# A change to a kernel

A Trainium2 kernel in Tile for eight cores. Each change is traced through the code before it is run; then its result is given, and at the end why.

## The inputs

From the reference program:

~~~python
D_MODEL = 1024
BATCH = 1
SEQ = 512
DEPTH = 1
N_MEM = 256
CHUNK = 128
A_GROUPS = 8
A_WIDTH = 1024
A_GROUP_DIM = A_WIDTH // A_GROUPS
B_HEADS = 10
B_WIDTH = 1280
B_HEAD_DIM = B_WIDTH // B_HEADS
CONV_WIDTH = 4
LRU_C = 8.0
C_HEADS = 4
C_HEAD_DIM = 256
C_WIDTH = C_HEADS * C_HEAD_DIM
N_BRANCH = 3
IN_WIDTH = 2 * A_WIDTH + 2 * B_WIDTH + C_WIDTH + N_BRANCH * D_MODEL
SPLIT_POINTS = (A_WIDTH, 2 * A_WIDTH, 2 * A_WIDTH + B_WIDTH, 2 * A_WIDTH + 2 * B_WIDTH,
                2 * A_WIDTH + 2 * B_WIDTH + C_WIDTH)
N_GROUPS = 4
EXPERTS_PER_GROUP = 4
N_EXPERTS = N_GROUPS * EXPERTS_PER_GROUP
TOP_K = 2
D_EXPERT = 256
ALPHA = (2 * DEPTH) ** 0.25
BETA = (8 * DEPTH) ** -0.25
LN_EPS = 1e-5
kernel_name = "hybrid_gmlp_rglru_memattn_hmoe_deepnorm"
_first_inputs = setup_float32
_narrow_inputs = setup_float32
~~~

The reference program's inputs, by name, type and shape, before any split over the cores:

~~~text
x: bfloat16 [1, 512, 1024]
mem: bfloat16 [1, 256, 1024]
ln_in_g: bfloat16 [1024]
ln_in_b: bfloat16 [1024]
ln_mem_g: bfloat16 [1024]
ln_mem_b: bfloat16 [1024]
w_in: bfloat16 [1, 1024, 8704]
b_in: bfloat16 [1, 8704]
ln_v_g: bfloat16 [1, 1024]
ln_v_b: bfloat16 [1, 1024]
w_s: bfloat16 [1, 8, 128, 128]
b_s: bfloat16 [1, 8, 128]
conv_w: bfloat16 [1, 4, 1280]
conv_b: bfloat16 [1, 1280]
w_a: bfloat16 [1, 10, 128, 128]
b_a: bfloat16 [1, 1280]
w_x: bfloat16 [1, 10, 128, 128]
b_x: bfloat16 [1, 1280]
lam: bfloat16 [1, 1280]
w_kv: bfloat16 [1, 1024, 2048]
p_a: bfloat16 [1, 1024, 1024]
p_b: bfloat16 [1, 1280, 1024]
p_c: bfloat16 [1, 1024, 1024]
w_o: bfloat16 [1, 1024, 1024]
b_o: bfloat16 [1, 1024]
ln1_g: bfloat16 [1, 1024]
ln1_b: bfloat16 [1, 1024]
w_rg: bfloat16 [1, 1024, 4]
b_rg: bfloat16 [1, 4]
w_re: bfloat16 [1, 1024, 16]
b_re: bfloat16 [1, 16]
w_up: bfloat16 [1, 16, 1024, 512]
w_down: bfloat16 [1, 16, 256, 1024]
ln2_g: bfloat16 [1, 1024]
ln2_b: bfloat16 [1, 1024]
~~~

## The kernel

This version passes the check below. Parts that the changes do not touch are left out, as marked.

~~~python
import numpy as np
import ml_dtypes
from contextlib import ExitStack
import concourse.bass as bass
from concourse import mybir
C8 = ("core_a", "core_b", "hbm")
AF = mybir.ActivationFunctionType
ALU = mybir.AluOpType
AX = mybir.AxisListType
BF = mybir.dt.bfloat16
F32 = mybir.dt.float32
ALPHA = 2.0 ** 0.25
EPS = 1e-5
BIG = 1.0e30
def input_shard_spec():
    return {
        "x": (None, C8, None),
        "mem": (None, C8, None),
        "w_s": (None, C8, None, None),
        "b_s": (None, C8, None),
        "ln_v_g": (None, C8),
        "ln_v_b": (None, C8),
# ... lines 23 to 63 left out
def kernel(tc, ins, outs):
# ... lines 65 to 68 left out
    t_pair = nc.inline_tensor(pair_np, name="tpair")
    t_core = nc.inline_tensor(core_np, name="tcore")
    psp = nc.sync.partition_id()
    ppe = nc.tensor.partition_id()
    V, S, T, G = nc.vector, nc.scalar, nc.tensor, nc.gpsimd
    ET = mybir.EngineType
    SYNC = mybir.DependencyInfo(mybir.DependencyClass.Sync, mybir.DependencyReason.DATA)
    def after(late, early):
        tc.add_manual_dep(late.ins, early.ins.name, SYNC, reason="issue order")
    with ExitStack() as es:
        W = es.enter_context(tc.sbuf_pool(name="w", bufs=1))
        PS = es.enter_context(tc.psum_pool(name="ps", bufs=1))
        def tl(shape, dt, name):
            return W.tile(shape, dt, name=name)
        def mm(name, shape=None, dt=F32):
            return PS.tile(shape or [128, 512], dt, name=name, tag="mm", bufs=6)
        def trp(name, shape, dt=BF):
            return PS.tile(shape, dt, name=name, tag="tr", bufs=2)
# ... lines 87 to 90 left out
        ctab = tl([128, 340], BF, "ctab")
# ... lines 92 to 97 left out
        w_q, w_v, w_xb = wB[:, :, 0:256], wB[:, :, 256:384], wB[:, :, 384:512]
        w_u, w_g, w_gX, w_xX = [tl([128, 8, 128], BF, n) for n in ("w_u", "w_g", "w_gX", "w_xX")]
# ... lines 100 to 108 left out
        bo2 = tl([2, 1024], BF, "bo2")
        row1 = tl([128, 2, 256], BF, "row1")
        row2 = tl([128, 2, 256], BF, "row2")
        pairt = tl([128, 128], F32, "pairt")
        pair8 = tl([128, 128], F32, "pair8")
        row3 = tl([128, 2, 128], BF, "row3")
        wr = tl([128, 8, 20], BF, "wr")
# ... lines 116 to 128 left out
        def halves(t):
            return t[:].rearrange("p a b -> p (a b)").rearrange("p (h r f) -> p h r f", h=2, r=8)
        x1_r, fin_r = halves(ob_r), oc_r
        rx = oa_r[:].rearrange("p a b -> p (a b)").rearrange("p (t f) -> p t f", t=4)
        cc = es.enter_context(tc.collective(
            replica_groups=[list(range(8))],
            shared_outs=[xTh[0][:, 1:9, :], xTh[1][:, 1:9, :], vst_r[:], sc_r[:], oc_r[:], oa_r[:], ob_r[:],
                         obx_r[:], y_r[:], g_r[:]],
            sems=20))
        es.enter_context(tc.manual_schedule(engines={ET.SP, ET.PE, ET.Pool, ET.DVE, ET.Activation}))
        nsem = [0]
        def bcast(dst, src, **kw):
            s = cc.sems[nsem[0]]
            nsem[0] += 1
            inc = cc.remote_dma_broadcast_einops(dst, src, remote_sem=s, **kw)
            trig = cc.last_trigger
            cc.wait_inc(s, inc, acquire=[dst])
            return trig
        AG = dict(repeat="R p f -> S p R f")
        AGR = dict(repeat="R (a b) f -> S (R a) b f", sizes={"b": 8})
        gate_dep = []
        bulk_q = []
        def ld(o, i, eng=None):
            d = (eng or nc.sync).dma_start(out=o, in_=i)
            if eng is None:
                for g in gate_dep:
                    after(d, g)
                gate_dep.clear()
            return d
        def bulk(o, i, depth=3):
            d = ld(o, i)
            if len(bulk_q) >= depth:
                after(d, bulk_q[-depth])
            bulk_q.append(d)
        def wload(t, off, n=128):
            bulk(t[:, :, :], w_in[:, bass.ds(off, n)].rearrange("(k p) n -> p k n", p=128))
        def wkv(t, off):
            bulk(t, ins["w_kv"][0][:, bass.ds(off, 256)].rearrange("(k p) n -> p k n", p=128))
        def vec(nm):
            a = ins[nm][:] if len(ins[nm].shape) == 1 else ins[nm][0]
            return a.rearrange("(n p) -> n p", p=128)
        dmy = tl([128, 2], F32, "dmy")
        epsc = tl([128, 2], F32, "epsc")
        V.memset(epsc[:, 0:1], EPS)
        V.memset(epsc[:, 1:2], EPS / (ALPHA * ALPHA))
        ld(xin[0:64, :], ins["x"][0])
        ld(xin[64:96, :], ins["mem"][0], nc.scalar)
        ld(stat[:], t_stat[:, :], nc.scalar)
        for i, nm in enumerate(["ln_in_g", "ln_in_b", "ln_mem_g", "ln_mem_b"]):
            ld(rowsL[8 * i:8 * i + 8, :], vec(nm), nc.scalar if i < 2 else nc.gpsimd)
        S.activation(dmy[:], epsc[:], AF.Sqrt)
        wload(w_xX, (psp // 4) * 128 + 3072)
        wload(w_xb, psp * 128 + 2048)
        wload(w_v, psp * 128 + 1024)
        ld(ctab[:], t_core[bass.ds(psp * 128, 128), :])
        for i, nm in enumerate(["b_a", "b_x", "lam"]):
            ld(rows3[10 * i:10 * i + 10, :], vec(nm))
        ld(rows1[0:68, :], vec("b_in"))
        ld(rows1[68:108, :], ins["conv_w"][0].rearrange("k (n p) -> (k n) p", p=128))
        ld(rows1[108:118, :], vec("conv_b"))
        ld(brow[:, 0:128], ins["b_in"][:, bass.ds(psp * 128 + 1024, 128)])
        ld(brow[:, 128:256], ins["b_s"][0])
        ld(brow[:, 256:384], ins["ln_v_g"][:, :])
        ld(brow[:, 384:512], ins["ln_v_b"][:, :])
        ld(wsr[:], ins["w_s"][0, 0])
        x1z = tl([128, 8, 32], BF, "x1z")
        G.memset(x1z[:], 0.0)
        ones = tl([1, 128], BF, "ones")
        G.memset(ones[:], 1.0)
        dums = tl([128, 512], BF, "dums")
        G.memset(dums[:], 0.0)
        zer = tl([128, 128], F32, "zer")
        G.memset(zer[:], 0.0)
        for h in range(2):
            V.memset(xTh[h][:, 0, :], 0.0)
        xb = tl([128, 516], BF, "xb")
        V.memset(xb[:, 0:3], 0.0)
        def warm(n, name, pool=None):
            dp_ = (pool or trp)(name, [128, 512], F32)
            for _ in range(n):
                T.matmul(dp_[:], lhsT=ident, rhs=dums[:], start=True, stop=True)
        def rstd_of(var, n, name, scale=1.0, eps=0):
            sd = tl([128, 4], F32, name + "_sd")
            rs = tl([128, 4], F32, name + "_rs")
            w = var.shape[-1]
            S.activation(sd[0:n, 0:w], var, AF.Sqrt, bias=epsc[0:n, eps:eps + 1], scale=scale)
            V.reciprocal(out=rs[0:n, 0:w], in_=sd[0:n, 0:w])
            return rs
        st0 = tl([96, 2, 6], F32, "st0")
        for c in range(2):
            V.bn_stats(out=st0[:, c, :], in_=xin[:, 512 * c:512 * (c + 1)])
        mv0 = tl([96, 2], F32, "mv0")
        V.bn_aggr(out=mv0[:], in_=st0[:].rearrange("p a b -> p (a b)"))
        rs0 = rstd_of(mv0[:, 1:2], 96, "ln0")
        pid_ps = trp("pid_ps", [128, 64], F32)
        T.matmul(pid_ps[:], lhsT=dums[:, 0:128], rhs=dums[:, bass.ds(ppe * 8, 64)], start=True, stop=True)
        cpL = trp("cpL", [128, 32])
        T.transpose(cpL[:], rowsL[:], ident[0:32, 0:32])
        colL = tl([128, 32], F32, "colL")
        S.copy(out=colL[:], in_=cpL[:])
        xhat = tl([96, 1024], BF, "xhat")
        xs = [tl([128, 4, 96], BF, "xs%d" % i) for i in range(2)]
        xps = [mm("xps%d" % i, [128, 2, 96], BF) for i in range(4)]
        for h in range(2):
            V.tensor_scalar(out=xhat[:, 512 * h:512 * h + 512], in0=xin[:, 512 * h:512 * h + 512],
                            scalar1=mv0[:, 0:1], scalar2=rs0[0:96, 0:1], op0=ALU.subtract, op1=ALU.mult)
            for j in range(4):
                k = 4 * h + j
                T.transpose(xps[k // 2][:, k % 2, :], xhat[:, 128 * k:128 * (k + 1)], ident[0:96, 0:96])
        for h in range(2):
            for j in range(4):
                k = 4 * h + j
                for (a, b, o) in ((0, 64, 0), (64, 96, 16)):
                    g_, b_ = colL[:, o + k:o + k + 1], colL[:, o + 8 + k:o + 9 + k]
                    src = xps[k // 2][:, k % 2, a:b]
                    if j < 2:
                        V.tensor_scalar(out=xs[h][:, j, a:b], in0=src, scalar1=g_, scalar2=b_,
                                        op0=ALU.mult, op1=ALU.add)
                    else:
                        xgate = S.activation(xs[h][:, j, a:b], src, AF.Identity, bias=b_, scale=g_)
        for h in range(2):
            bcast(xTh[h][:, 1:9, :], xs[h][:].rearrange("p k t -> p (k t)"), **AG)
        gate_dep.append(xgate)
        wload(w_gX, (psp // 4) * 128 + 4352)
        wload(w_g, psp * 128 + 3328)
        for i, (nm, off) in enumerate((("w_a", psp), ("w_x", psp), ("w_a", psp // 4 + 8), ("w_x", psp // 4 + 8))):
            ld(wax[:, i, :], ins[nm][0, bass.ds(off, 1), :, :].rearrange("o p n -> (o p) n"))
        wload(w_u, psp * 128)
        wkv(w_k, (psp % 4) * 256)
        wload(w_q, (psp % 4) * 256 + 4608, 256)
        wkv(w_vv, (psp % 4) * 256 + 1024)
        for i in range(3):
            wload(w_m[i], psp * 128 + 5632 + 1024 * i)
        bulk(p_a[:], ins["p_a"][0].rearrange("(p k) n -> p k n", p=128))
        bulk(p_c[:], ins["p_c"][0].rearrange("(j p t) n -> p j t n", p=128, t=2))
        bulk(p_b[:, 0:8, :], ins["p_b"][0, 0:1024, :].rearrange("(p k) n -> p k n", p=128), 4)
        ld(p_b[:, 8:10, :], ins["p_b"][0, 1024:1280, :].rearrange("(k p) n -> p k n", p=128))
        wov = ins["w_o"][0].rearrange("(k p) n -> p k n", p=128)
        def wol(i):
            bulk(wo[:, 2 * i:2 * i + 2, :], wov[:, 2 * i:2 * i + 2, :])
        for c in range(2):
            ld(bo2[c:c + 1, :], ins["b_o"][:, :])
        wol(0)
        bulk(wo[:, 2:3, :], wov[:, 2:3, :])
        warm(9, "warm0")
        cps = trp("cps", [128, 26], F32)
        T.matmul(cps[:, 0:20], lhsT=rows1[:], rhs=ctab[0:118, 0:20], start=True, stop=True)
        T.matmul(cps[:, 20:26], lhsT=rows3[:], rhs=ctab[0:30, 20:26], start=True, stop=True)
        cols = tl([128, 26], F32, "cols")
        V.tensor_copy(out=cols[:], in_=cps[:])
# ... lines 279 to 282 left out
        V.tensor_scalar(out=hb[:, 0:4], in0=cols[:, 20:24], scalar1=0.5, scalar2=None, op0=ALU.mult)
        V.tensor_scalar(out=hb[:, 4:7], in0=cols[:, 7:10], scalar1=0.5, scalar2=None, op0=ALU.mult)
        spt = tl([128, 2], F32, "spt")
        S.activation(spt[:], cols[:, 24:26], AF.Softplus, scale=-1.0)
        S.activation(dmy[:], spt[:], AF.Gelu_apprx_tanh)
        V.tensor_scalar(out=hb[:, 8:10], in0=spt[:], scalar1=4.0, scalar2=None, op0=ALU.mult)
        V.tensor_scalar(out=hb[:, 10:12], in0=spt[:], scalar1=-4.0, scalar2=None, op0=ALU.mult)
        warm(4, "warm0b")
        xT4 = [t[:].rearrange("p r (k t) -> p r k t", k=4) for t in xTh]
        def xk(k, a=1, b=9):
            return xT4[k // 4][:, a:b, k % 4, 0:64]
        def xd(k, s, n):
            return xT4[k // 4][:, bass.ds(s, n), k % 4, 0:64]
# ... lines 296 to 320 left out
        def conv(E, src, o, n, cw, cb):
            d = xc[:, o:o + n]
            E.tensor_scalar(out=d, in0=src[:, 0:n], scalar1=cols[:, cw:cw + 1], scalar2=cb, op0=ALU.mult, op1=ALU.add)
            for k in range(1, 4):
                E.scalar_tensor_tensor(out=d, in0=src[:, k:k + n], scalar=cols[:, cw + k:cw + k + 1], in1=d,
                                       op0=ALU.mult, op1=ALU.add)
            E.tensor_copy(out=xcb[:, o:o + n], in_=d)
        V.tensor_scalar(out=xX[:, 0:3], in0=xX[:, 0:3], scalar1=ctab[:, 338:339], scalar2=None, op0=ALU.mult)
# ... lines 329 to 350 left out
        S.copy(out=vgb[:].rearrange("p a b -> p (a b)"), in_=vgp[:])
# ... lines 352 to 375 left out
        for c in range(4):
            V.bn_aggr(out=mvv[:, c, :], in_=vst4[:, c, :, :])
        gx = ti
        V.scalar_tensor_tensor(out=gx[:], in0=ti[:], scalar=1.0, in1=xc[:], op0=ALU.add, op1=ALU.mult)
        V.tensor_copy(out=kT[:].rearrange("p a b -> p (a b)"), in_=kps[:])
        rsv = rstd_of(mvv[:, :, 1:2].rearrange("p c o -> p (c o)"), 128, "lnv")
        S.activation(dmy[:], spt[:], AF.Exp)
        vn = tl([128, 4, 128], BF, "vn")
        for c in range(4):
            V.tensor_scalar(out=vn[:, c, :], in0=vg[:, c, :], scalar1=mvv[:, c, 0:1], scalar2=rsv[:, c:c + 1],
                            op0=ALU.subtract, op1=ALU.mult)
        V.tensor_mul(vn[:], vn[:], vgb[:, 0:1, :].broadcast_to((128, 4, 128)))
        V.tensor_add(vn[:], vn[:], vgb[:, 1:2, :].broadcast_to((128, 4, 128)))
        aa = tl([128, 640], F32, "aa")
        S.activation(aa[:, 512:640], tr[:, 512:640], AF.Exp, bias=hb[:, 11:12], scale=hb[:, 11:12])
        S.activation(aa[:, 0:512], tr[:, 0:512], AF.Exp, bias=hb[:, 10:11], scale=hb[:, 10:11])
        qT = tl([128, 2, 256], BF, "qT")
        qps = mm("qps")
        h4 = (ppe // 4) * 4 + 1
        for d in range(2):
# ... lines 396 to 399 left out
        a2 = tl([128, 640], F32, "a2")
        S.activation(a2[:], aa[:], AF.Square)
        S.activation(th[:, 512:640], tr[:, 512:640], AF.Tanh, bias=hb[:, 9:10], scale=hb[:, 9:10])
        S.activation(th[:, 0:512], tr[:, 0:512], AF.Tanh, bias=hb[:, 8:9], scale=hb[:, 8:9])
        for d in range(2):
            V.tensor_scalar(out=qT[:, d, :], in0=qps[:, 256 * d:256 * d + 256], scalar1=c_q[d], scalar2=None,
                            op0=ALU.add)
        vv = tl([128, 2, 2, 128], BF, "vv")
        vvp = mm("vvp")
        def vv_mm(mt):
            for k in range(8):
                T.matmul(vvp[:, 256 * mt:256 * mt + 256], lhsT=memT[:, k, 128 * mt:128 * mt + 128], rhs=w_vv[:, k, :],
                         start=(k == 0), stop=(k == 7))
        vv_mm(0)
        vv_mm(1)
        S.copy(out=vv[:], in_=vvp[:].rearrange("p (m d t) -> p m t d", m=2, t=2))
        sgp = mm("sgp")
        T.matmul(sgp[:].rearrange("p (c t) -> p c t", c=4), lhsT=ones[:],
                 rhs=brow[:, 128:256].unsqueeze(1).broadcast_to((1, 4, 128)), start=True, stop=False)
        for c in range(4):
            T.matmul(sgp[:, 128 * c:128 * c + 128], lhsT=vn[:, c, :], rhs=wT[:], start=False, stop=(c == 3))
        sps = mm("sps")
        for t in range(2):
            for d in range(2):
# ... lines 424 to 426 left out
        oag = V.tensor_mul(oa[:], sgp[:], uT[:])
        bcast(oa_r[:], oa[:], **AGR)
        acu = tl([128, 128], F32, "acu")
        mxs = tl([128, 2], F32, "mxs")
        V.reduce_max(out=mxs[:], in_=sps[:].rearrange("p (t m) -> p t m", t=2), axis=AX.X)
        V.tensor_scalar(out=mxs[:], in0=mxs[:], scalar1=-0.0625, scalar2=None, op0=ALU.mult)
        V.scalar_tensor_tensor(out=th[:], in0=a2[:], scalar=1.0, in1=th[:], op0=ALU.add, op1=ALU.mult)
        pe = tl([128, 2, 256], F32, "pe")
        ssum = tl([128, 2], F32, "ssum")
        for t in range(2):
            S.activation(pe[:, t, :], sps[:, 256 * t:256 * t + 256], AF.Exp, bias=mxs[:, t:t + 1], scale=0.0625,
                         accum_out=ssum[:, t:t + 1])
        S.activation(a2[:, 512:640], th[:, 512:640], AF.Sqrt, scale=0.25)
        S.activation(a2[:, 0:512], th[:, 0:512], AF.Sqrt, scale=0.25)
        V.tensor_tensor_scan(acu[:], aa[:, 512:640], zer[:], 1.0, op0=ALU.mult, op1=ALU.add)
        rsum = tl([128, 2], F32, "rsum")
        V.reciprocal(out=rsum[:], in_=ssum[:])
        pn = tl([128, 2, 256], BF, "pn")
        for t in range(2):
            V.tensor_scalar(out=pn[:, t, :], in0=pe[:, t, :], scalar1=rsum[:, t:t + 1], scalar2=None, op0=ALU.mult)
        mps_ = []
        def merge(i, mids={}):
            mp = mm("mp")
            for k in range(8):
                if k in mids:
                    mids[k]()
                T.matmul(mp[:], lhsT=w_m[i][:, k, :], rhs=xk(k), start=(k == 0), stop=(k == 7))
            mps_.append(mp)
        tm = [None] * 3
        def mact(i, mp):
            t = tl([128, 512], F32, "tm%d" % i)
            S.activation(t[:], mp[:], AF.Tanh, bias=hb[:, 4 + i:5 + i], scale=0.5)
            tm[i] = t
        ptp = trp("ptp", [128, 2, 256])
        pT = tl([128, 2, 256], BF, "pT")
        oc = tl([128, 512], BF, "oc")
        def pt_mid():
            for t in range(2):
                for mt in range(2):
                    T.transpose(ptp[:, mt, 128 * t:128 * t + 128], pn[:, t, 128 * mt:128 * mt + 128], ident)
            V.tensor_copy(out=pT[:].rearrange("p a b -> p (a b)"), in_=ptp[:].rearrange("p a b -> p (a b)"))
        def oc_mid():
            ocp = mm("ocp")
            for d in range(2):
                for mt in range(2):
                    T.matmul(ocp[:, 256 * d:256 * d + 256], lhsT=vv[:, mt, d, :], rhs=pT[:, mt, :],
                             start=(mt == 0), stop=(mt == 1))
            S.copy(out=oc[:], in_=ocp[:])
            bcast(oc_r[:], oc[:], **AG)
# ... lines 476 to 481 left out
        V.tensor_mul(bx[:, 512:640], gx[:, 512:640], a2[:, 512:640])
        V.tensor_tensor_scan(hh[:, 512:640], aa[:, 512:640], bx[:, 512:640], 0.0, op0=ALU.mult, op1=ALU.add)
        V.tensor_copy(out=scs[:, 0:1], in_=acu[:, 127:128])
        V.tensor_copy(out=scs[:, 1:2], in_=hh[:, 639:640])
        bcast(sc_r[:], scs[:], **AG)
        V.tensor_mul(bx[:, 0:512], gx[:, 0:512], a2[:, 0:512])
        V.tensor_tensor_scan(hh[:, 0:512], aa[:, 0:512], bx[:, 0:512], 0.0, op0=ALU.mult, op1=ALU.add)
        ob = tl([128, 640], BF, "ob")
        V.tensor_mul(ob[:, 0:512], hh[:, 0:512], gg[:, 0:512])
        bcast(ob_r[:], ob[:, 0:512], **AGR)
        mact(2, mps_[1])
        merge(1)
        mact(1, mps_[2])
        S.activation(dmy[:], spt[:], AF.Sqrt)
        msk = ctab[:, 330:338]
        sa = tl([128, 8], F32, "sa")
        sb = tl([128, 8], F32, "sb")
        V.scalar_tensor_tensor(out=sa[:], in0=sc_r[:, :, 0], scalar=-1.0, in1=msk, op0=ALU.add, op1=ALU.mult)
        V.tensor_mul(sb[:], sc_r[:, :, 1], msk)
        V.tensor_scalar(out=sa[:], in0=sa[:], scalar1=1.0, scalar2=None, op0=ALU.add)
        hi = tl([128, 8], F32, "hi")
        V.tensor_tensor_scan(hi[:], sa[:], sb[:], 0.0, op0=ALU.mult, op1=ALU.add)
        V.scalar_tensor_tensor(out=hh[:, 512:640], in0=acu[:], scalar=hi[:, 7:8], in1=hh[:, 512:640],
                               op0=ALU.mult, op1=ALU.add)
        obg = V.tensor_mul(ob[:, 512:640], hh[:, 512:640], gg[:, 512:640])
        bcast(obx_r[:], ob[:, 512:640], **AG)
# ... lines 508 to 511 left out
        def rowq(t, nms, n=4):
            for j, nm in enumerate(nms):
                a = ins[nm][0].rearrange("(q n) -> q n", q=n)
                ld(t[:, j, :], a.unsqueeze(1).broadcast_to((n, 128 // n, 1024 // n)))
        for i in (0, 2, 1):
            V.tensor_scalar(out=tm[i][:], in0=tm[i][:], scalar1=0.5 / ALPHA, scalar2=0.5 / ALPHA,
                            op0=ALU.mult, op1=ALU.add)
        pa_ps = mm("pa_ps")
        for k in range(8):
            T.matmul(pa_ps[:], lhsT=p_a[:, k, :], rhs=oa_r[:, k, :], start=(k == 0), stop=(k == 7))
        y2 = tl([128, 512], F32, "y2")
        V.tensor_mul(y2[:], tm[0][:], pa_ps[:])
        pc_ps = mm("pc_ps")
        oc5 = oc_r[:].rearrange("p (h j) (d t) -> p h j d t", h=2, d=2)
        for k in range(8):
# ... lines 527 to 530 left out
        V.tensor_add(y[:], y[:], y2[:])
        pb_ps = [mm("pb_ps%d" % h, [128, 256]) for h in range(2)]
        for h in range(2):
            for k in range(8):
                T.matmul(pb_ps[h][:], lhsT=p_b[:, k, :], rhs=ob_r[:, k, 256 * h:256 * h + 256], start=(k == 0), stop=False)
            for k in range(2):
                T.matmul(pb_ps[h][:], lhsT=p_b[:, 8 + k, :], rhs=obx_r[:, 4 * k + 2 * h:4 * k + 2 * h + 2, :],
                         start=False, stop=(k == 1))
        yb = tl([128, 512], BF, "yb")
        for h in range(2):
            sl_ = slice(256 * h, 256 * h + 256)
            V.tensor_mul(y2[:, sl_], tm[1][:, sl_], pb_ps[h][:])
            ybg = V.tensor_add(yb[:, sl_], y[:, sl_], y2[:, sl_])
        bcast(y_r[:], yb[:].rearrange("p (s t) -> p s t", s=8), rearrange="R p S t -> S p R t")
        gate_dep.append(ybg)
        wuv = ins["w_up"][0].rearrange("e (k p) n -> e p k n", p=128)
        def wul(e, i, a=0):
            bulk(wup[e][:, 4 * i + a:4 * i + 4, :], wuv[e, :, 4 * i + a:4 * i + 4, :])
        ld(pairt[:], t_pair[:, 0:128])
        rowq(row1, ["ln1_g", "ln1_b"])
        wul(0, 0)
        ld(wr[:, :, 0:4], ins["w_rg"][0].rearrange("(k p) n -> p k n", p=128))
        ld(wr[:, :, 4:20], ins["w_re"][0].rearrange("(k p) n -> p k n", p=128))
        ld(brr[:, 0:4], ins["b_rg"][:, :])
        ld(brr[:, 4:20], ins["b_re"][:, :])
        wul(0, 1)
        bulk(wup[1][:, 0:1, :], wuv[1, :, 0:1, :])
        mps = [mm("mps%d" % h, [128, 256]) for h in range(2)]
        for h in range(2):
            for k in range(8):
                q, j = k // 2, k % 2
                T.matmul(mps[h][32 * q:32 * q + 32, 128 * j:128 * j + 128],
                         lhsT=xs[k // 4][:, k % 4, 32 * h:32 * h + 32], rhs=ident, start=(j == 0), stop=False)
            for q in range(4):
                T.matmul(mps[h][32 * q:32 * q + 32, :], lhsT=ia2[:, 0:32], rhs=bo2[:, 256 * q:256 * q + 256],
                         start=False, stop=False)
        warm(3, "warm1", mm)
        for h in range(2):
            for k in range(8):
                for q in range(4):
                    T.matmul(mps[h][32 * q:32 * q + 32, :], lhsT=y_r[:, k, 32 * h:32 * h + 32],
                             rhs=wo[:, k, 256 * q:256 * q + 256], start=False, stop=(k == 7))
        def ln_bn(ap, name):
            st = tl([128, 6], F32, name + "_st")
            V.bn_stats(out=st[:], in_=ap)
            return st
        def ln_mv(st, name):
            mv = tl([128, 2], F32, name + "_mv")
            V.bn_aggr(out=mv[:], in_=st[:])
            V.scalar_tensor_tensor(out=mv[:, 1:2], in0=mv[:, 0:1], scalar=mv[:, 0:1], in1=mv[:, 1:2],
                                   op0=ALU.mult, op1=ALU.add)
            return mv
        def ln_comb(mv, comb, name):
            pp = trp(name + "_pp", [128, 2], F32)
            T.matmul(pp[:], lhsT=comb, rhs=mv[:], start=True, stop=True)
            nv = tl([128, 1], F32, name + "_nv")
            V.tensor_scalar(out=nv[:], in0=pp[:, 0:1], scalar1=pp[:, 0:1], scalar2=pp[:, 1:2],
                            op0=ALU.mult, op1=ALU.subtract)
            sd = tl([128, 1], F32, name + "_sd")
            S.activation(sd[:], nv[:], AF.Sqrt, bias=epsc[:, 1:2], scale=-1.0)
            return pp[:, 0:1], sd
        x1s = [tl([128, 8, 32], BF, "x1s%d" % h) for h in range(2)]
        zc = [tl([128, 256], F32, "zc%d" % h) for h in range(2)]
        rs1 = [tl([128, 1], F32, "rs1%d" % h) for h in range(2)]
        x1w = [tl([128, 256], BF, "x1w%d" % h) for h in range(2)]
        x1p = [mm("x1p%d" % h, [128, 2, 4, 32], BF) for h in range(2)]
        def zc_of(h):
            V.scalar_tensor_tensor(out=zc[h][:], in0=mps[h][:], scalar=c1[h][0], in1=row1[:, 0, :],
                                   op0=ALU.subtract, op1=ALU.mult)
        def x1w_of(h):
            V.reciprocal(out=rs1[h][:], in_=c1[h][1][:])
            V.scalar_tensor_tensor(out=x1w[h][:], in0=zc[h][:], scalar=rs1[h][:], in1=row1[:, 1, :],
                                   op0=ALU.mult, op1=ALU.add)
            for b in range(2):
                T.transpose(x1p[h][:, b, :, :].rearrange("p q t -> p (q t)"), x1w[h][:, 128 * b:128 * b + 128], ident)
        def x1_send(h):
            x1g = V.tensor_copy(out=x1s[h][:].rearrange("p (q b) t -> p q b t", q=4),
                                in_=x1p[h][:].rearrange("p b q t -> p q b t"))
            bcast(x1_r[:, h, :, :], x1s[h][:].rearrange("p k t -> p (k t)"), **AG)
            return x1g
        mv10 = ln_mv(ln_bn(mps[0][:], "ln10"), "ln10")
        st11 = ln_bn(mps[1][:], "ln11")
        c1 = [ln_comb(mv10, pairt[:], "ln10")]
        zc_of(0)
        warm(4, "warm1b", mm)
        x1w_of(0)
        mv11 = ln_mv(st11, "ln11")
        x1_send(0)
        c1.append(ln_comb(mv11, pairt[:], "ln11"))
        S.activation(dmy[:], spt[:], AF.Exp)
        zc_of(1)
        warm(3, "warm1c", mm)
        x1w_of(1)
        x1g = x1_send(1)
        for j in range(2):
            G.tensor_copy(out=x1z[:, j:8:2, 16 * j:16 * j + 16], in_=x1s[1][:, j:8:2, 16:32])
        gate_dep.append(x1g)
        wul(1, 0, 1)
        wul(1, 1)
        wdv = ins["w_down"][0].rearrange("e (k p) n -> p (e k) n", p=128)
        lps = trp("lps", [64, 20], F32)
        for h in range(2):
            for k in range(8):
                T.matmul(lps[32 * h:32 * h + 32, :], lhsT=x1s[h][:, k, :], rhs=wr[:, k, :], start=(k == 0), stop=False)
            T.matmul(lps[32 * h:32 * h + 32, :], lhsT=ones[:, 0:32], rhs=brr[:], start=False, stop=True)
        warm(2, "warm2", mm)
        lg = tl([64, 20], F32, "lg")
        V.tensor_copy(out=lg[:], in_=lps[:])
        ngm = tl([64, 1], F32, "ngm")
        V.reduce_max(out=ngm[:], in_=lg[:, 0:4], axis=AX.X)
        gm4 = tl([64, 4], F32, "gm4")
        V.tensor_scalar(out=gm4[:], in0=lg[:, 0:4], scalar1=ngm[:], scalar2=None, op0=ALU.is_ge)
        nm = tl([64, 2], F32, "nm")
        V.tensor_scalar(out=nm[:, 0:1], in0=ngm[:], scalar1=-1.0, scalar2=None, op0=ALU.mult)
        V.tensor_scalar(out=gm4[:], in0=gm4[:], scalar1=-1.0, scalar2=BIG, op0=ALU.add, op1=ALU.mult)
        ml = tl([64, 16], F32, "ml")
        V.tensor_add(ml[:].rearrange("p (g e) -> p g e", g=4), lg[:, 4:20].rearrange("p (g e) -> p g e", g=4),
                     gm4[:].unsqueeze(2).broadcast_to((64, 4, 4)))
        m8 = tl([64, 8], F32, "m8")
        V.max(out=m8[:], in_=ml[:])
        V.tensor_scalar(out=nm[:, 1:2], in0=m8[:, 0:1], scalar1=-1.0, scalar2=None, op0=ALU.mult)
        eg = tl([64, 4], F32, "eg")
        sg = tl([64, 2], F32, "sg")
        S.activation(eg[:], lg[:, 0:4], AF.Exp, bias=nm[:, 0:1], accum_out=sg[:, 0:1])
        ee = tl([64, 16], F32, "ee")
        S.activation(ee[:], ml[:], AF.Exp, bias=nm[:, 1:2])
        S.activation(dmy[:], spt[:], AF.Silu)
        em = tl([64, 16], F32, "em")
        V.scalar_tensor_tensor(out=em[:], in0=ml[:], scalar=m8[:, 1:2], in1=ee[:], op0=ALU.is_ge, op1=ALU.mult)
        V.reduce_sum(out=sg[:, 1:2], in_=em[:], axis=AX.X)
        dn = tl([64, 1], F32, "dn")
        V.tensor_mul(dn[:], sg[:, 0:1], sg[:, 1:2])
        V.reciprocal(out=dn[:], in_=dn[:])
        gt = tl([64, 16], BF, "gt")
        V.tensor_scalar(out=gt[:], in0=em[:], scalar1=dn[:], scalar2=1.0 / ALPHA, op0=ALU.mult, op1=ALU.mult)
        gb = tl([128, 2, 512], BF, "gb")
        CH = [(0, 0, 2), (1, 0, 1), (1, 1, 1)]
        hTs = [tl([128, 4, 128 * m], BF, "hT%d" % i) for i, (_, _, m) in enumerate(CH)]
        def up_mm(i, e, f, mid=None):
            h, t0, m = CH[i]
            n = 16 * m
            pt = mm("hgu", [128, 2, 128 * m])
            for j, o in enumerate((128 * f, 256 + 128 * f)):
                if j == 1 and mid is not None:
                    mid()
                for k in range(8):
                    T.matmul(pt[:, j, :], lhsT=wup[e][:, k, o:o + 128],
                             rhs=x1_r[:, h, :, 32 * k + 16 * t0:32 * k + 16 * t0 + n], start=(k == 0), stop=(k == 7))
            return pt
        def up_ew(i, e, f, pt):
            h, t0, m = CH[i]
            n = 128 * m
            sl = W.tile([128, 256], BF, name="sl", tag="sl", bufs=2)
            S.activation(sl[:, 0:n], pt[:, 0, :], AF.Silu)
            hu = W.tile([128, 256], BF, name="hu", tag="hu", bufs=4)
            V.tensor_mul(hu[:, 0:n], pt[:, 1, :], sl[:, 0:n])
            return hu
        def up_gb(i, e, f, hu):
            h, t0, m = CH[i]
            n = 128 * m
            V.tensor_mul(hTs[i][:, 2 * e + f, :].rearrange("p (t s a) -> p s t a", t=m, s=8),
                         hu[:, 0:n].rearrange("p (s t a) -> p s t a", t=m, s=8),
                         gb[:, e, :].rearrange("p (s h t a) -> p h s t a", h=2, t=2, s=8)[:, h, :, t0:t0 + m, :])
        def up(i, e, f):
            up_gb(i, e, f, up_ew(i, e, f, up_mm(i, e, f)))
        def down(i):
            h, t0, m = CH[i]
            s = cc.sems[nsem[0]]
            nsem[0] += 1
            inc = 0
            for t in range(m):
                tt = 2 * h + t0 + t
                st_ = wo[:, tt, :]
                nd = 4 if i == 2 else 2
                w = 1024 // nd
                dps = [mm("dp%d" % c, [128, w]) for c in range(nd)]
                cs = [slice(w * c, w * c + w) for c in range(nd)]
                def dmm(c, f):
                    T.matmul(dps[c][:], lhsT=hTs[i][:, f, 128 * t:128 * t + 128], rhs=wdn[:, f, cs[c]],
                             start=(f == 0), stop=(f == 3))
                for c in range(nd):
                    for f in range(3 if t == 0 else 4):
                        dmm(c, f)
                for c in range(nd):
                    if t == 0:
                        dmm(c, 3)
                    (V.tensor_copy if c % 2 else S.copy)(out=st_[:, cs[c]], in_=dps[c][:])
                    inc += cc.remote_dma_broadcast_einops(rx[:, tt, cs[c]], st_[:, cs[c]], remote_sem=s,
                                                          rearrange="R (S a) f -> S (R a) f")
            cc.wait_inc(s, inc, acquire=[rx[:, 2 * h + t0:2 * h + t0 + m, :]])
        def resid(i):
            h = CH[i][0]
            fps = mm("fps", [128, 128 if i == 2 else 256])
            for k in range(8):
                q, j = k // 2, k % 2
                if i == 2:
                    T.matmul(fps[32 * q:32 * q + 32, :], lhsT=x1z[:, k, :], rhs=ident, start=(j == 0), stop=False)
                else:
                    T.matmul(fps[32 * q:32 * q + 32, 128 * j:128 * j + 128], lhsT=x1s[h][:, k, :], rhs=ident,
                             start=(j == 0), stop=False)
            return fps
        def reduce(i, fps):
            h, t0, m = CH[i]
            if i == 2:
                for j in range(2):
                    for q in range(4):
                        c = 256 * q + 128 * j
                        T.matmul(fps[32 * q:32 * q + 32, :], lhsT=fold[j], rhs=rx[:, 2 * h + t0, c:c + 128],
                                 start=False, stop=(j == 1))
            else:
                for t in range(t0, t0 + m):
                    for q in range(4):
                        T.matmul(fps[32 * q:32 * q + 32, :], lhsT=fold[t], rhs=rx[:, 2 * h + t, 256 * q:256 * q + 256],
                                 start=False, stop=(t == t0 + m - 1))
            return ln_mv(ln_bn(fps[:], "ln2%d" % i), "ln2%d" % i)
        def store(i, gate=None):
            h, t0, m = CH[i]
            n, k0 = 16 * m, 32 * h + 16 * t0
            ov = out[0].rearrange("(r t) (c n) -> c t r n", r=8, c=2)
            for c in range(2):
                eng = nc.scalar if i == 2 and c else nc.sync
                d = eng.dma_start(out=ov[c, k0:k0 + n], in_=fin_r[64 * c + k0:64 * c + k0 + n, :, :])
                if gate is not None:
                    after(d, gate)
        def finish(i, fps, mv):
            h, t0, m = CH[i]
            w = 128 if i == 2 else 256
            row = row3 if i == 2 else row2
            mu, sd = ln_comb(mv, pair8[:] if i == 2 else pairt[:], "ln2%d" % i)
            z = tl([128, w], F32, "z2%d" % i)
            V.scalar_tensor_tensor(out=z[:], in0=fps[:], scalar=mu, in1=row[:, 0, :], op0=ALU.subtract, op1=ALU.mult)
            rs = tl([128, 1], F32, "rs2%d" % i)
            V.reciprocal(out=rs[:], in_=sd[:])
            fo = tl([128, w], BF, "fo%d" % i)
            foi = V.scalar_tensor_tensor(out=fo[:], in0=z[:], scalar=rs[:], in1=row[:, 1, :], op0=ALU.mult, op1=ALU.add)
            n, k0 = 16 * m, 32 * h + 16 * t0
            if i == 1:
                s = cc.sems[nsem[0]]
                nsem[0] += 1
                inc = 0
                for q in range(4):
                    c, o = q // 2, 256 * (q % 2)
                    inc += cc.remote_dma_broadcast_einops(
                        fin_r[64 * c + k0:64 * c + k0 + n, :, o:o + w], fo[32 * q + 16 * t0:32 * q + 16 * t0 + n, :],
                        remote_sem=s, **AG)
                cc.wait_inc(s, inc, acquire=[fin_r[64 * c + k0:64 * c + k0 + n, :, :] for c in range(2)])
            else:
                for c in range(2):
                    dst = fin_r[64 * c + k0:64 * c + k0 + n, :, :].rearrange("p r (j f) -> p r j f", f=w)
                    bcast(dst, fo[64 * c:64 * c + 64, :], repeat="R (j t) f -> S t R j f", sizes={"j": 512 // w})
            return foi
        gtp = trp("gtp", [16, 64])
        p0 = up_mm(0, 0, 0)
        T.transpose(gtp[:], gt[:], ident[0:64, 0:64])
# ... lines 785 to 791 left out
        rowq(row3, ["ln2_g", "ln2_b"], 8)
        ld(pair8[:], t_pair[:, 128:256])
        p1 = up_mm(0, 0, 1)
        hu0 = up_ew(0, 0, 0, p0)
        hu1 = up_ew(0, 0, 1, p1)
        hu2 = up_ew(0, 1, 0, up_mm(0, 1, 0))
        for e2 in range(2):
            gbp = trp("gbp", [128, 512], F32)
            T.matmul(gbp[:], lhsT=ctab[0:16, 74 + 128 * e2:74 + 128 * (e2 + 1)],
                     rhs=g_r[:].rearrange("p r t -> p (r t)"), start=True, stop=True)
            (S.copy if e2 else V.tensor_copy)(out=gb[:, e2, :], in_=gbp[:])
        up_gb(0, 0, 0, hu0)
        up_gb(0, 0, 1, hu1)
        up_gb(0, 1, 0, hu2)
        up(0, 1, 1)
        down(0)
        fpsA = resid(0)
        for f in range(2):
            up(1, 0, f)
        up(1, 1, 0)
        mvA = reduce(0, fpsA)
        up(1, 1, 1)
        S.activation(dmy[:], spt[:], AF.Sqrt)
        finish(0, fpsA, mvA)
        store(0)
        S.activation(dmy[:], spt[:], AF.Silu)
        down(1)
        fpsB = resid(1)
        for f in range(2):
            up(2, 0, f)
        up(2, 1, 0)
        mvB = reduce(1, fpsB)
        up(2, 1, 1)
        S.activation(dmy[:], spt[:], AF.Sqrt)
        down(2)
        finish(1, fpsB, mvB)
        fpsC = resid(2)
        V.tensor_copy(out=dmy[:], in_=row3[:, :, 0])
        wrm = trp("wrm", [128, 2], F32)
        T.matmul(wrm[:], lhsT=pair8[:], rhs=pair8[:, 0:2], start=True, stop=True)
        warm(2, "warm3", mm)
        mvC = reduce(2, fpsC)
        store(1, finish(2, fpsC, mvC))
        store(2)
~~~

## The check

Each version is built for the chip and then run in the instruction-level simulator with its race detector on. The run must end, and the outputs must be finite and agree with the reference within bounds. A version can fail by a data race, a semaphore race, a deadlock, NaN or inf, wrong values, a read of memory that it has not written, or a refusal by the build. The simulator fills memory that was never written with NaN and refuses most reads of bytes that still belong to an earlier tile. Tile gives a tile its slot at its first write; tiles of one tag take their slots in the order in which the code first writes them, while other ready work may be reordered; a deadlock over slots is found when the kernel is built.

## Change 1, to the kernel above

~~~diff
--- before.py
+++ after.py
@@ -168,24 +168,23 @@
             a = ins[nm][:] if len(ins[nm].shape) == 1 else ins[nm][0]
             return a.rearrange("(n p) -> n p", p=128)
         dmy = tl([128, 2], F32, "dmy")
-        epsc = tl([128, 2], F32, "epsc")
-        V.memset(epsc[:, 0:1], EPS)
-        V.memset(epsc[:, 1:2], EPS / (ALPHA * ALPHA))
+        V.memset(dmy[:], 1.0)
         ld(xin[0:64, :], ins["x"][0])
         ld(xin[64:96, :], ins["mem"][0], nc.scalar)
         ld(stat[:], t_stat[:, :], nc.scalar)
         for i, nm in enumerate(["ln_in_g", "ln_in_b", "ln_mem_g", "ln_mem_b"]):
             ld(rowsL[8 * i:8 * i + 8, :], vec(nm), nc.scalar if i < 2 else nc.gpsimd)
-        S.activation(dmy[:], epsc[:], AF.Sqrt)
-        wload(w_xX, (psp // 4) * 128 + 3072)
-        wload(w_xb, psp * 128 + 2048)
-        wload(w_v, psp * 128 + 1024)
-        ld(ctab[:], t_core[bass.ds(psp * 128, 128), :])
+        S.activation(dmy[:], dmy[:], AF.Softplus)
         for i, nm in enumerate(["b_a", "b_x", "lam"]):
             ld(rows3[10 * i:10 * i + 10, :], vec(nm))
         ld(rows1[0:68, :], vec("b_in"))
         ld(rows1[68:108, :], ins["conv_w"][0].rearrange("k (n p) -> (k n) p", p=128))
         ld(rows1[108:118, :], vec("conv_b"))
+        ld(pairt[:], t_pair[:, 0:128])
+        wload(w_xX, (psp // 4) * 128 + 3072)
+        wload(w_xb, psp * 128 + 2048)
+        wload(w_v, psp * 128 + 1024)
+        ld(ctab[:], t_core[bass.ds(psp * 128, 128), :])
         ld(brow[:, 0:128], ins["b_in"][:, bass.ds(psp * 128 + 1024, 128)])
         ld(brow[:, 128:256], ins["b_s"][0])
         ld(brow[:, 256:384], ins["ln_v_g"][:, :])
@@ -203,16 +202,19 @@
             V.memset(xTh[h][:, 0, :], 0.0)
         xb = tl([128, 516], BF, "xb")
         V.memset(xb[:, 0:3], 0.0)
+        wmt = [None]
         def warm(n, name, pool=None):
-            dp_ = (pool or trp)(name, [128, 512], F32)
+            if pool is mm and wmt[0] is not None:
+                dp_ = wmt[0]
+            else:
+                dp_ = (pool or trp)(name, [128, 512], F32)
+            if pool is mm:
+                wmt[0] = dp_
             for _ in range(n):
                 T.matmul(dp_[:], lhsT=ident, rhs=dums[:], start=True, stop=True)
-        def rstd_of(var, n, name, scale=1.0, eps=0):
-            sd = tl([128, 4], F32, name + "_sd")
+        def rstd_of(var, n, name):
             rs = tl([128, 4], F32, name + "_rs")
-            w = var.shape[-1]
-            S.activation(sd[0:n, 0:w], var, AF.Sqrt, bias=epsc[0:n, eps:eps + 1], scale=scale)
-            V.reciprocal(out=rs[0:n, 0:w], in_=sd[0:n, 0:w])
+            G.tensor_scalar(out=rs[0:n, 0:var.shape[-1]], in0=var, scalar1=EPS, scalar2=-0.5, op0=ALU.add, op1=ALU.pow)
             return rs
         st0 = tl([96, 2, 6], F32, "st0")
         for c in range(2):
@@ -436,9 +438,9 @@
         for t in range(2):
             S.activation(pe[:, t, :], sps[:, 256 * t:256 * t + 256], AF.Exp, bias=mxs[:, t:t + 1], scale=0.0625,
                          accum_out=ssum[:, t:t + 1])
+        V.tensor_tensor_scan(acu[:], aa[:, 512:640], zer[:], 1.0, op0=ALU.mult, op1=ALU.add)
         S.activation(a2[:, 512:640], th[:, 512:640], AF.Sqrt, scale=0.25)
         S.activation(a2[:, 0:512], th[:, 0:512], AF.Sqrt, scale=0.25)
-        V.tensor_tensor_scan(acu[:], aa[:, 512:640], zer[:], 1.0, op0=ALU.mult, op1=ALU.add)
         rsum = tl([128, 2], F32, "rsum")
         V.reciprocal(out=rsum[:], in_=ssum[:])
         pn = tl([128, 2, 256], BF, "pn")
@@ -492,7 +494,6 @@
         mact(2, mps_[1])
         merge(1)
         mact(1, mps_[2])
-        S.activation(dmy[:], spt[:], AF.Sqrt)
         msk = ctab[:, 330:338]
         sa = tl([128, 8], F32, "sa")
         sb = tl([128, 8], F32, "sb")
@@ -546,7 +547,6 @@
         wuv = ins["w_up"][0].rearrange("e (k p) n -> e p k n", p=128)
         def wul(e, i, a=0):
             bulk(wup[e][:, 4 * i + a:4 * i + 4, :], wuv[e, :, 4 * i + a:4 * i + 4, :])
-        ld(pairt[:], t_pair[:, 0:128])
         rowq(row1, ["ln1_g", "ln1_b"])
         wul(0, 0)
         ld(wr[:, :, 0:4], ins["w_rg"][0].rearrange("(k p) n -> p k n", p=128))
@@ -575,31 +575,29 @@
             V.bn_stats(out=st[:], in_=ap)
             return st
         def ln_mv(st, name):
-            mv = tl([128, 2], F32, name + "_mv")
-            V.bn_aggr(out=mv[:], in_=st[:])
+            mv = tl([128, 3], F32, name + "_mv")
+            V.bn_aggr(out=mv[:, 0:2], in_=st[:])
+            V.tensor_scalar(out=mv[:, 2:3], in0=mv[:, 0:1], scalar1=-1.0, scalar2=None, op0=ALU.mult)
             V.scalar_tensor_tensor(out=mv[:, 1:2], in0=mv[:, 0:1], scalar=mv[:, 0:1], in1=mv[:, 1:2],
                                    op0=ALU.mult, op1=ALU.add)
             return mv
         def ln_comb(mv, comb, name):
-            pp = trp(name + "_pp", [128, 2], F32)
+            pp = trp(name + "_pp", [128, 3], F32)
             T.matmul(pp[:], lhsT=comb, rhs=mv[:], start=True, stop=True)
-            nv = tl([128, 1], F32, name + "_nv")
-            V.tensor_scalar(out=nv[:], in0=pp[:, 0:1], scalar1=pp[:, 0:1], scalar2=pp[:, 1:2],
-                            op0=ALU.mult, op1=ALU.subtract)
-            sd = tl([128, 1], F32, name + "_sd")
-            S.activation(sd[:], nv[:], AF.Sqrt, bias=epsc[:, 1:2], scale=-1.0)
-            return pp[:, 0:1], sd
+            va = tl([128, 1], F32, name + "_va")
+            V.tensor_scalar(out=va[:], in0=pp[:, 0:1], scalar1=pp[:, 2:3], scalar2=pp[:, 1:2], op0=ALU.mult, op1=ALU.add)
+            rs = tl([128, 1], F32, name + "_rs")
+            G.tensor_scalar(out=rs[:], in0=va[:], scalar1=EPS / (ALPHA * ALPHA), scalar2=-0.5, op0=ALU.add, op1=ALU.pow)
+            return pp[:, 0:1], rs
         x1s = [tl([128, 8, 32], BF, "x1s%d" % h) for h in range(2)]
         zc = [tl([128, 256], F32, "zc%d" % h) for h in range(2)]
-        rs1 = [tl([128, 1], F32, "rs1%d" % h) for h in range(2)]
         x1w = [tl([128, 256], BF, "x1w%d" % h) for h in range(2)]
         x1p = [mm("x1p%d" % h, [128, 2, 4, 32], BF) for h in range(2)]
         def zc_of(h):
             V.scalar_tensor_tensor(out=zc[h][:], in0=mps[h][:], scalar=c1[h][0], in1=row1[:, 0, :],
                                    op0=ALU.subtract, op1=ALU.mult)
         def x1w_of(h):
-            V.reciprocal(out=rs1[h][:], in_=c1[h][1][:])
-            V.scalar_tensor_tensor(out=x1w[h][:], in0=zc[h][:], scalar=rs1[h][:], in1=row1[:, 1, :],
+            V.scalar_tensor_tensor(out=x1w[h][:], in0=zc[h][:], scalar=c1[h][1][:], in1=row1[:, 1, :],
                                    op0=ALU.mult, op1=ALU.add)
             for b in range(2):
                 T.transpose(x1p[h][:, b, :, :].rearrange("p q t -> p (q t)"), x1w[h][:, 128 * b:128 * b + 128], ident)
@@ -617,9 +615,8 @@
         mv11 = ln_mv(st11, "ln11")
         x1_send(0)
         c1.append(ln_comb(mv11, pairt[:], "ln11"))
-        S.activation(dmy[:], spt[:], AF.Exp)
         zc_of(1)
-        warm(3, "warm1c", mm)
+        warm(5, "warm1c", mm)
         x1w_of(1)
         x1g = x1_send(1)
         for j in range(2):
@@ -633,7 +630,8 @@
             for k in range(8):
                 T.matmul(lps[32 * h:32 * h + 32, :], lhsT=x1s[h][:, k, :], rhs=wr[:, k, :], start=(k == 0), stop=False)
             T.matmul(lps[32 * h:32 * h + 32, :], lhsT=ones[:, 0:32], rhs=brr[:], start=False, stop=True)
-        warm(2, "warm2", mm)
+        warm(3, "warm2", mm)
+        wmt[0] = None
         lg = tl([64, 20], F32, "lg")
         V.tensor_copy(out=lg[:], in_=lps[:])
         ngm = tl([64, 1], F32, "ngm")
@@ -693,11 +691,9 @@
                          gb[:, e, :].rearrange("p (s h t a) -> p h s t a", h=2, t=2, s=8)[:, h, :, t0:t0 + m, :])
         def up(i, e, f):
             up_gb(i, e, f, up_ew(i, e, f, up_mm(i, e, f)))
-        def down(i):
+        def down(i, mid=None):
             h, t0, m = CH[i]
-            s = cc.sems[nsem[0]]
-            nsem[0] += 1
-            inc = 0
+            s, inc = None, 0
             for t in range(m):
                 tt = 2 * h + t0 + t
                 st_ = wo[:, tt, :]
@@ -711,6 +707,11 @@
                 for c in range(nd):
                     for f in range(3 if t == 0 else 4):
                         dmm(c, f)
+                if mid is not None:
+                    mid()
+                if s is None:
+                    s = cc.sems[nsem[0]]
+                    nsem[0] += 1
                 for c in range(nd):
                     if t == 0:
                         dmm(c, 3)
@@ -756,11 +757,9 @@
             h, t0, m = CH[i]
             w = 128 if i == 2 else 256
             row = row3 if i == 2 else row2
-            mu, sd = ln_comb(mv, pair8[:] if i == 2 else pairt[:], "ln2%d" % i)
+            mu, rs = ln_comb(mv, pair8[:] if i == 2 else pairt[:], "ln2%d" % i)
             z = tl([128, w], F32, "z2%d" % i)
             V.scalar_tensor_tensor(out=z[:], in0=fps[:], scalar=mu, in1=row[:, 0, :], op0=ALU.subtract, op1=ALU.mult)
-            rs = tl([128, 1], F32, "rs2%d" % i)
-            V.reciprocal(out=rs[:], in_=sd[:])
             fo = tl([128, w], BF, "fo%d" % i)
             foi = V.scalar_tensor_tensor(out=fo[:], in0=z[:], scalar=rs[:], in1=row[:, 1, :], op0=ALU.mult, op1=ALU.add)
             n, k0 = 16 * m, 32 * h + 16 * t0
@@ -811,18 +810,14 @@
         up(1, 1, 0)
         mvA = reduce(0, fpsA)
         up(1, 1, 1)
-        S.activation(dmy[:], spt[:], AF.Sqrt)
-        finish(0, fpsA, mvA)
+        down(1, lambda: finish(0, fpsA, mvA))
         store(0)
-        S.activation(dmy[:], spt[:], AF.Silu)
-        down(1)
         fpsB = resid(1)
         for f in range(2):
             up(2, 0, f)
         up(2, 1, 0)
         mvB = reduce(1, fpsB)
         up(2, 1, 1)
-        S.activation(dmy[:], spt[:], AF.Sqrt)
         down(2)
         finish(1, fpsB, mvB)
         fpsC = resid(2)
~~~

### Trace

1. The diff, hunk by hunk:
 - Setup: `epsc` goes; `dmy` is set to 1.0 and run through Softplus in place; on the SP queue `pairt` loads early, and `w_xX`, `w_xb`, `w_v`, `ctab` load after the row vectors.
 - `warm`: calls with `pool is mm` share one PSUM tile held in `wmt[0]` (tag `mm`, 6 slots).
 - `rstd_of`: a GpSimd add and pow in place of Sqrt plus reciprocal.
 - The `acu` scan moves above two ScalarE Sqrts; one dummy Sqrt goes.
 - `ld(pairt)` leaves the place after `gate_dep.append(ybg)`.
 - `ln_mv` and `ln_comb`: a third column, -mean; GpSimd pow gives `rs`; `rs1` goes.
 - Around x1: the dummy Exp goes, `warm1c` and `warm2` grow, `wmt[0] = None` follows.
 - `down` takes `mid` and picks its semaphore later; `finish` drops its reciprocal.
 - Tail: `finish(0)` runs inside `down(1)`, `store(0)` after it; three dummy activations go.

2. Setup. `V.memset(dmy[:], 1.0)` precedes `S.activation(dmy[:], dmy[:], AF.Softplus)`, so the bytes read are written, by a tracked cross-engine dependency. `epsc` was read in the printed code only by the dummy Sqrt, `rstd_of` and `ln_comb`, and all three are rewritten. Some lines are left out; no printed line reads it any more. The moved loads keep their relative bulk order (`w_xX`, `w_xb`, `w_v`), so `bulk_q[-3]` names the same DMAs. `t_pair` is created before any of this, and `pairt` is its own one-buffer tile, first read in `ln_comb`.

3. The gate. `ld` attaches every entry of `gate_dep` to the first SP load and clears the list. Formerly that was `ld(pairt...)` after `ybg`; now it is the first load of `rowq(row1, ...)`. Could the early `pairt` load catch a gate? `gate_dep` is empty there, since the first append is `xgate`. The later gate still lands on one SP load ahead of `wul(0, 0)`. Nothing is lost.

4. GpSimd operands. `rstd_of` reads `mv0[:, 1:2]` (96 partitions) and `mvv[:, :, 1:2]` as [128, 4], both SBUF. `ln_comb` reads `va`, also SBUF, and writes `rs` in SBUF. The Trainium skill's PSUM page forbids GpSimd any PSUM operand; `pp` is touched only by VectorE, so the rule holds. Whether pow is accepted as a GpSimd ALU operation the Trainium skill does not say. It remains a small unknown. Numerically (var + EPS)^-0.5 equals 1/sqrt(var + EPS). `rsv[:, c:c + 1]` needs four columns, and `var.shape[-1]` is 4 there and 1 for `ln0`.

5. `ln_mv` and `ln_comb` algebra. `bn_aggr` fills columns 0 and 1; column 2 is -mean; then column 1 becomes mean² + var. All three columns of `mv[:]` are written before the matmul reads them. `pp` is [128, 3]: m, E2, -m. `va = m * (-m) + E2`, the variance with positive sign; then `EPS / (ALPHA * ALPHA)` is added and the power taken. The old form was sqrt(-(m² - E2) + eps), then reciprocal. Same value. `scalar1=pp[:, 2:3]` and `scalar2=pp[:, 1:2]` are fp32 pointer scalars in PSUM; the skill's PSUM page says pointer scalars do not count against the one-PSUM-tensor limit, and both have one dtype. `c1[h][1]` is now `rs`, and `x1w_of` uses it as the multiplier directly; `finish` likewise. No reciprocal is left over. Names `ln10_rs`, `ln11_rs`, `ln20_rs` to `ln22_rs`, `ln0_rs`, `lnv_rs` are all distinct, so no one-buffer tag is shared.

6. The shared warm tile. First `mm` writes in order: `mps0`, `mps1`, warm tile, `x1p0`, `x1p1`, then `hgu` after `warm2`. Of those before `hgu`, live at worst: three of six. The warm tile's last write, in `warm2`, comes before the first `hgu` matmul on PE, so it can be released by then. `wmt[0] = None` makes `warm3` take a fresh tile. Only TensorE writes it, so no bank conflict arises. If a left-out line calls `warm` with `mm` earlier, the tile would be held longer; no printed line does.

7. Does `down(1, lambda: finish(0, ...))` close a cycle over slots? First writes: `fpsA`, four `hgu`, then `dp0`, `dp1`. With strict rotation over six slots, `dp1` would land on `fpsA`'s slot. `fpsA` is released by `z`, which needs the `pp` matmul, which PE now issues after `dp1`'s first write. That would hang. Is rotation the rule? The unchanged tail tests it: `fpsB`, four `hgu`, then four `dp` of `down(2)`, with `finish(1, fpsB, mvB)` issued after `down(2)`. Rotation would put its `dp1` on `fpsB` and hang the passing version too. Slots therefore come from whatever is free. For `down(1)`, the `hgu` tiles are read by `up_ew` before it, so their slots free without PE's later work; live are `fpsA`, `dp0`, `dp1`, three of six. The `tr` slot for `pp` follows the two `gbp` tiles, already copied out.

8. Inside `down(1)`: `m` = 1, `nd` = 2, so `mid` runs once. PE order is `dmm(0,0..2)`, `dmm(1,0..2)`, `pp`, `dmm(0,3)`, `dmm(1,3)`. The open groups in `dp0` and `dp1` sit in other banks than `pp`, so its `first_mm` clears nothing of theirs. `pp` waits for `mvA`, which waits for `rx` of `down(0)` from all cores; every core sent that before reaching here.

9. Semaphores. Before: `finish(0)` took two, then `down(1)` one. Now `s` is picked after `mid()`, so `finish(0)` again takes the same two and `down(1)` the next. For `down(0)`, `m` = 2: `s is None` only on `t` = 0, so both trips add to one `inc`. `down(2)` has no `mid`. Indices and totals are unchanged.

10. `store(0)` after `down(1)` reads `fin_r` acquired by the waits in `finish(0)`; even if its queue also waits for `rx` of `down(1)`, no core's send of that depends on a store. Similarly, a GpSimd pow queued behind a collective wait delays only: for `ln11`, peers send x1 half 0 before that point; for `finish(1)`, peers send `down(2)` before theirs.

11. The `acu` scan reads `aa[:, 512:640]` and `zer`, written earlier, and only ScalarE lines lay between its old and new place. VectorE order is unchanged. The removed dummy activations wrote only `dmy`; the Trainium skill says a compiler pass puts a table load before each activation that needs one.

12. Weighing. No fault was found. The riskiest new access is `dp1`'s first write while `fpsA` is held across the `pp` matmul; it is closed by the unchanged `down(2)` then `finish(1, fpsB, mvB)`, which needs the same freedom of slots with more tiles live. What remains is whether the build takes pow on GpSimd, and the left-out lines. The forecast is a pass.

Verdict before the run: it passes the check (chance of passing: 86 in 100).

### Result

The version was refused by the build.

~~~text
AssertionError: tensor_scalar on nc.gpsimd: op0=add and op1=pow must each be one of bypass, add, subtract, mult, max, min, is_equal, is_gt, is_ge, is_le, is_lt, the Pool engine's TENSOR_SCALAR op set (neuron-cc: NCC_IXCG966 "Instruction engine check failed (Pool)"; a bit-vector op pair is a Vector-engine-only form there, NCC_IBIR766). not_equal and the bit-vector ops run on nc.vector.tensor_scalar; divide, pow, mod and abs_max on neither engine's tensor_scalar
~~~

## Trying a fix

The message refuses a `tensor_scalar` on `nc.gpsimd` with `op0=add` and `op1=pow`. Its list for the Pool engine holds add but not pow, and it adds that neither engine's `tensor_scalar` takes pow, so moving the call to `V` would not help. Change 1 wrote this pair in two places: `rstd_of` with EPS, used for `ln0` and `lnv`, and `ln_comb` with `EPS / (ALPHA * ALPHA)`. `rstd_of` is called first, so its line likely raised the message; `ln_comb` would raise the same one. Step 4 left pow's acceptance open. A repair has to supply (variance + eps)^-0.5 from accepted instructions at both places. A ScalarE Sqrt with an `epsc` bias and a VectorE reciprocal do so, as in the passing kernel. `ln_comb` must still return the inverse, since `x1w_of` and `finish` multiply by it directly.

~~~diff
--- before.py
+++ after.py
@@ -170,4 +170,7 @@
         dmy = tl([128, 2], F32, "dmy")
         V.memset(dmy[:], 1.0)
+        epsc = tl([128, 2], F32, "epsc")
+        V.memset(epsc[:, 0:1], EPS)
+        V.memset(epsc[:, 1:2], EPS / (ALPHA * ALPHA))
         ld(xin[0:64, :], ins["x"][0])
         ld(xin[64:96, :], ins["mem"][0], nc.scalar)
@@ -215,5 +218,7 @@
         def rstd_of(var, n, name):
             rs = tl([128, 4], F32, name + "_rs")
-            G.tensor_scalar(out=rs[0:n, 0:var.shape[-1]], in0=var, scalar1=EPS, scalar2=-0.5, op0=ALU.add, op1=ALU.pow)
+            w = var.shape[-1]
+            S.activation(rs[0:n, 0:w], var, AF.Sqrt, bias=epsc[0:n, 0:1])
+            V.reciprocal(out=rs[0:n, 0:w], in_=rs[0:n, 0:w])
             return rs
         st0 = tl([96, 2, 6], F32, "st0")
@@ -588,5 +593,6 @@
             V.tensor_scalar(out=va[:], in0=pp[:, 0:1], scalar1=pp[:, 2:3], scalar2=pp[:, 1:2], op0=ALU.mult, op1=ALU.add)
             rs = tl([128, 1], F32, name + "_rs")
-            G.tensor_scalar(out=rs[:], in0=va[:], scalar1=EPS / (ALPHA * ALPHA), scalar2=-0.5, op0=ALU.add, op1=ALU.pow)
+            S.activation(rs[:], va[:], AF.Sqrt, bias=epsc[:, 1:2])
+            V.reciprocal(out=rs[:], in_=rs[:])
             return pp[:, 0:1], rs
         x1s = [tl([128, 8, 32], BF, "x1s%d" % h) for h in range(2)]
~~~

No printed pow remains, and Sqrt with an `epsc` bias and an in-place reciprocal both occur in the passing kernel. `va` is already the positive variance, so the default scale of 1 is right. In `down(1)` the Sqrt waits for `pp` and `va`, neither of which needs a later ScalarE instruction, so no cycle arises. The remaining risk is a fault the refusal hid, in the shared warm tile, the moved `store(0)` or the slots held across `mid`. Chance of passing: 86 in 100.

The patched version passed the check.

The run confirms that the build takes the Sqrt and reciprocal put in place of the two pow calls and that values, slots and semaphores hold with the rest of the change kept; the patched version was not run on a chip. The patch cures the fault for the check. It gives up the GpSimd arithmetic in `rstd_of` and `ln_comb`, so ScalarE runs their Sqrt again. The two sites were mended together, so neither was tested alone. No other printed line uses pow.

## Why change 1 failed

An engine accepts a `tensor_scalar` only if each of its two operations is in that engine's own set for the instruction; the rule comes from the build's assertion. Before the change, `rstd_of` and `ln_comb` were protected because ScalarE took the root through `AF.Sqrt` and `V.reciprocal` inverted it, so no `tensor_scalar` had to take a power.

On a chip. The build refuses this version, so no program exists and nothing reaches a chip.

The trace in hindsight. Step 4 is where the trace went wrong. It left the acceptance of pow as "a small unknown", and step 12 carried that into a forecast of a pass at 86. The two calls were checked for memory, shape and algebra, but an unproved operation was treated as probably legal.

The printed code gave a warning. Every other printed `tensor_scalar` uses add, subtract, mult or is_ge, and every compute call printed with `G` is a memset or a copy. The passing kernel takes Sqrt on ScalarE and a reciprocal on VectorE, two instructions where one pow would have served. An operation found nowhere in the printed kernel, on an engine whose printed `G` calls do no arithmetic, was the riskiest part of the change; step 12 named `dp1` instead.

Two smaller slips did not decide the case. Step 4 says `pp` is touched only by VectorE, but the TensorE matmul in `ln_comb` writes it; its conclusion that GpSimd does not touch `pp` holds. Step 10 speaks of a GpSimd pow queued behind a collective wait, but `cc.wait_inc` as called here only declares a count and itself holds no engine; this core's later accesses of the buffers in `acquire=` wait. Its conclusion of no hang there is not affected.

The slot reasoning of step 7 and the semaphore reasoning of step 9 concern lines that the patched version keeps, and it passes with them.

To carry over. When a change moves arithmetic to another engine, check each op0 and op1 against that engine's own list for that instruction: pow is on neither GpSimd's nor VectorE's `tensor_scalar`. An operation the kernel uses nowhere else is an open risk, not a small one.
